# A change to a kernel

A Trainium2 kernel in Tile. Each change is traced through the code before it is run; then its result is given, and at the end why.

## The inputs

From the reference program:

~~~python
D_MODEL = 1024
BATCH = 1
SEQ = 2048
DEPTH = 2
MEM_LEN = 256
MIX_W = D_MODEL
GROUP_W = MIX_W // 4
N_FOX_HEADS = 4
N_SB_HEADS = 4
N_MLA_HEADS = 4
N_MEM_HEADS = 4
HEAD_DIM = GROUP_W // 4
MLA_Q_RANK = 256
MLA_KV_RANK = 128
MLA_NOPE = HEAD_DIM
MLA_ROPE = 32
MLA_V = GROUP_W // N_MLA_HEADS
ROPE_THETA = 10000.0
BLOCK_Q = 128
LN_EPS = 1e-5
RMS_EPS = 1e-6
FOX_FORGET_BIAS_INIT = 3.0
DEEPNORM_ALPHA = (2 * DEPTH) ** 0.25
DEEPNORM_BETA = (8 * DEPTH) ** -0.25
SPLIT_SIZES = (GROUP_W, GROUP_W, GROUP_W, N_FOX_HEADS,
               GROUP_W, GROUP_W, GROUP_W,
               MLA_Q_RANK, MLA_KV_RANK, MLA_ROPE,
               GROUP_W,
               MIX_W)
IN_COLS = sum(SPLIT_SIZES)
kernel_name = 'hybrid_fox_stickbreak_mla_memory_deepnorm'
_drawn_inputs = setup_inputs
def setup_inputs(seed: int = 0) -> dict:
    key = jax.random.key(seed)
    ks = jax.random.split(key, 18)
    f32 = jnp.float32
    nrm = lambda k, shape: jax.random.normal(k, shape, f32)
    return {
        'x': nrm(ks[0], (BATCH, SEQ, D_MODEL)),
        'mem': nrm(ks[1], (BATCH, MEM_LEN, D_MODEL)),
        'ln_in_g': 1.0 + 0.02 * nrm(ks[2], (D_MODEL,)),
        'ln_in_b': 0.02 * nrm(ks[3], (D_MODEL,)),
        'mem_ln_g': 1.0 + 0.02 * nrm(ks[4], (D_MODEL,)),
        'mem_ln_b': 0.02 * nrm(ks[5], (D_MODEL,)),
        'w_in': nrm(ks[6], (DEPTH, D_MODEL, IN_COLS)) * D_MODEL ** -0.5,
        'b_forget': FOX_FORGET_BIAS_INIT + 0.1 * nrm(ks[7], (DEPTH, N_FOX_HEADS)),
        'mla_q_norm_g': 1.0 + 0.02 * nrm(ks[8], (DEPTH, MLA_Q_RANK)),
        'w_mla_q_up': nrm(ks[9], (DEPTH, MLA_Q_RANK, N_MLA_HEADS * (MLA_NOPE + MLA_ROPE))) * MLA_Q_RANK ** -0.5,
        'mla_kv_norm_g': 1.0 + 0.02 * nrm(ks[10], (DEPTH, MLA_KV_RANK)),
        'w_mla_kv_up': nrm(ks[11], (DEPTH, MLA_KV_RANK, N_MLA_HEADS * (MLA_NOPE + MLA_V))) * MLA_KV_RANK ** -0.5,
        'w_mem_kv': nrm(ks[12], (DEPTH, D_MODEL, 2 * GROUP_W)) * D_MODEL ** -0.5,
        'w_out': nrm(ks[13], (DEPTH, MIX_W, D_MODEL)) * (MIX_W ** -0.5 * DEEPNORM_BETA),
        'ln_g': 1.0 + 0.02 * nrm(ks[14], (DEPTH, D_MODEL)),
        'ln_b': 0.02 * nrm(ks[15], (DEPTH, D_MODEL)),
    }
def setup_inputs(seed=0):
    import zlib
    import numpy as np
    out = dict(_drawn_inputs(seed))
    spreads = {}
    factors = {'mem': 3.798,
     'ln_in_g': 2.77,
     'ln_in_b': 2.906,
     'mem_ln_g': 8.0,
     'mem_ln_b': 8.0,
     'b_forget': 64.0,
     'mla_q_norm_g': 8.0,
     'w_mla_q_up': 3.846,
     'mla_kv_norm_g': 8.0,
     'w_mla_kv_up': 3.198,
     'w_mem_kv': 3.494}
    for name, (base, spread) in spreads.items():
        noise = np.random.default_rng([zlib.crc32(name.encode()), seed]).standard_normal(out[name].shape)
        drawn = base * np.exp(spread * noise) if base else spread * noise
        out[name] = __import__('jax').numpy.asarray(drawn.astype(out[name].dtype))
    for name, factor in factors.items():
        out[name] = (out[name] * factor).astype(out[name].dtype)
    return out
~~~

## The kernel

This version passes the check below. Parts that the changes do not touch are left out, as marked.

~~~python
import math
from contextlib import ExitStack
import concourse.bass as bass
import concourse.tile as tile
from concourse import bass_isa, mybir
from concourse.masks import make_identity
from concourse._compat import with_exitstack
F16 = mybir.dt.float16
BF16 = mybir.dt.bfloat16
F32 = mybir.dt.float32
I32 = mybir.dt.int32
AF = mybir.ActivationFunctionType
ALU = mybir.AluOpType
AX = mybir.AxisListType
D = 1024
S = 2048
DEPTH = 2
MEM = 256
P = 128
KC = D // P
NT = S // P
NCH = S // 512
# ... lines 23 to 26 left out
MLA_SCALE = 96.0 ** -0.5
EXPM = 0x7F800000
NEG = -1.0e38
C_Q = {"fox": 0, "sb": 772, "mem": 1956}
C_K = {"fox": 256, "sb": 1028}
# ... lines 32 to 42 stand in the diff
                  w_in, b_forget, mla_q_norm_g, w_mla_q_up, mla_kv_norm_g, w_mla_kv_up, w_mem_kv,
                  w_out, ln_g, ln_b, cos_t, sin_t, cs_d, out):
    nc = tc.nc
    x = x[0]
    mem = mem[0]
    out = out[0]
    def pool(name, bufs, space=None):
        if space is None:
            return ctx.enter_context(tc.tile_pool(name=name, bufs=bufs))
        return ctx.enter_context(tc.tile_pool(name=name, bufs=bufs, space=space))
    cp = pool("cp", 1)
    hp = pool("hp", NCH)
    kp = pool("kp", 5)
# ... lines 56 to 68 stand in the diff
    sm2 = pool("sm2", 2)
    scp = pool("scp", 1)
    ps_s = pool("ps_s", 2, bass.MemoryType.PSUM)
    ps_o = pool("ps_o", 1, bass.MemoryType.PSUM)
    ps_p = pool("ps_p", 2, bass.MemoryType.PSUM)
    ps_g = pool("ps_g", 1, bass.MemoryType.PSUM)
    dr = pool("dr", 1, bass.MemoryType.DRAM)
    V, A, G, T = nc.vector, nc.scalar, nc.gpsimd, nc.tensor
    dma = nc.sync.dma_start
    dmaT = nc.sync.dma_start_transpose
    uid = [0]
    def nm(s):
        uid[0] += 1
        return f"{s}_{uid[0]}"
# ... lines 83 to 86 left out
    masks = {}
    for kind, base in (("c", 0), ("s", -1)):
        m = cp.tile([P, P], BF16, name="mask_" + kind)
# ... lines 90 to 100 stand in the diff
        V.tensor_scalar(bound, bound, 2.0 ** -90, None, op0=ALU.max)
        V.tensor_scalar(s.bitcast(I32), bound.bitcast(I32), EXPM, EXPM, op0=ALU.bitwise_and, op1=ALU.bitwise_xor)
        V.tensor_scalar(u.bitcast(I32), bound.bitcast(I32), EXPM, None, op0=ALU.bitwise_and)
        V.tensor_scalar(s, s, 2.0 ** 13, None, op0=ALU.mult)
        V.tensor_scalar(u, u, 2.0 ** -14, None, op0=ALU.mult)
        return s, u
    def absmax(dst, src):
        V.tensor_reduce(dst, src, axis=AX.X, op=ALU.max, apply_absolute_value=True)
    def allmax(m, n):
        r = smp.tile([P, 8], F32, name=nm("am"), tag="am", bufs=4)
        G.partition_all_reduce(r[:, :n], m[:, :n], P, bass_isa.ReduceOp.max)
        return r
# ... lines 113 to 135 stand in the diff
        m = smp.tile([P, 8], F32, name=nm("gb"), tag="gb", bufs=4)
        absmax(m[:, 0:1], g)
        if b is None:
            V.tensor_scalar(m[:, 2:3], m[:, 0:1], f, None, op0=ALU.mult)
        else:
            absmax(m[:, 1:2], b)
            V.tensor_scalar(m[:, 2:3], m[:, 0:1], m[:, 1:2], f, op0=ALU.add, op1=ALU.mult)
        return pow2(m[:, 2:3])
# ... lines 144 to 146 left out
        V.tensor_scalar(y.bitcast(I32), v.bitcast(I32), 1, None, op0=ALU.logical_shift_right)
        V.tensor_scalar(y.bitcast(I32), y.bitcast(I32), -1.0, float(0x5F3759DF), op0=ALU.mult, op1=ALU.add)
        for _ in range(4):
# ... lines 150 to 153 left out
    def granule(name, shape=(P, 1024), dt=F32):
        return sbp.tile(list(shape), dt, name=nm(name), tag="sb")
# ... lines 156 to 168 left out
        for t, xt in enumerate(xs):
# ... lines 170 to 176 left out
        for t, xt in enumerate(xs):
            V.scalar_tensor_tensor(xt, xt, mv[:, 0, t:t + 1], gb[0], op0=ALU.subtract, op1=ALU.mult)
            V.scalar_tensor_tensor(xt, xt, mv[:, 1, t:t + 1], gb[1], op0=ALU.mult, op1=ALU.add)
    def to_T(xt, dst, pool_lo):
        hi, lo, both = hl_tile(D)
        A.copy(hi, xt)
        (G if pool_lo else V).tensor_tensor(lo, xt, hi, op=ALU.subtract)
        dmaT(dst, both)
    def mm3(ps, lw, rw, first=True, last=True):
        n = len(lw)
        for k in range(n):
            (lh, ll), (rh, rl) = lw[k], rw[k]
# ... lines 189 to 215 stand in the diff
        dma(memTd, mt2)
        return s, u
    def scores(kind, h, i, b, qs, ks, qr, kr):
        n = min(1024, (i + 1) * P - 1024 * b)
        ps = ps_s.tile([P, 1024], F32, name=nm("s"), tag="s")
        subs = [(c, min(512, n - 512 * (c - 2 * b))) for c in (2 * b, 2 * b + 1) if n > 512 * (c - 2 * b)]
        j = i % 4
        npass = 3 if kind == "mla" else 2
# ... lines 224 to 244 left out
        t = phl.tile([P, 2048], F16, name=nm("hl"), tag="phl")
# ... lines 246 to 248 left out
    def softmax_tile(kind, h, i, j, qs, ks, qr, kr, fb, sc, nsc, su):
        sm = smp.tile([P, 8], F32, name=nm("sm"), tag="sm", bufs=12)
        nb = i // 8 + 1
        n_all = (i + 1) * P
        at = []
        for b in range(nb):
# ... lines 255 to 260 left out
            at.append(t)
        if nb == 2:
            V.tensor_tensor(sm[:, 0:1], sm[:, 0:1], sm[:, 1:2], op=ALU.max)
        V.tensor_scalar(sm[:, 2:3], sm[:, 0:1], nsc, LN_TOP, op0=ALU.mult, op1=ALU.add)
        col = h * 4 + i % 4
        for b, t in enumerate(at):
            A.activation(t, t, AF.Exp, scale=sc, bias=sm[:, 2:3], accum_out=su[:, b, col:col + 1])
        def half(b, pt):
# ... lines 269 to 279 stand in the diff
        carry = [None]
        def half(b, pt):
            ps, n = scores("sb", h, i, b, qs, ks, None, None)
            keep, w = granule("kp")[:, :n], granule("sg")[:, :n]
            A.activation(keep, ps[:, :n], AF.Sigmoid, scale=nsc)
            A.activation(w, ps[:, :n], AF.Sigmoid, scale=sc)
            cy = TOP if carry[0] is None else carry[0]
            V.tensor_tensor_scan(keep[:, ::-1], keep[:, ::-1], keep[:, ::-1], cy, op0=ALU.mult, op1=ALU.bypass)
            G.tensor_scalar(w[:, n - 1:n], w[:, n - 1:n], cy, 1.0, op0=ALU.mult, op1=ALU.mult)
            G.tensor_tensor(w[:, :n - 1], w[:, :n - 1], keep[:, 1:n], op=ALU.mult)
            if b:
                ct = smp.tile([P, 8], F32, name=nm("cy"), tag="cy", bufs=8)
                V.tensor_copy(ct[:, 0:1], keep[:, 0:1])
                carry[0] = ct[:, 0:1]
            hi, lo, both = hl_tile(n)
            A.copy(hi, w)
# ... lines 296 to 311 stand in the diff
        A.copy(dst, other)
        V.tensor_tensor(dst, own, dst, op=ALU.add)
    def emit_g(og, sg, dst):
        G.tensor_tensor(og, og, sg, op=ALU.mult)
        for u in range(2):
            src = og[:, u * 256:(u + 1) * 256]
            gh = op.tile([P, 2, 256], F16, name=nm("gh"), tag="gh")
            A.copy(gh[:, 0], src)
            G.tensor_tensor(gh[:, 1], src, gh[:, 0], op=ALU.subtract)
            dma(dst[:, :, u * 256:(u + 1) * 256], gh)
# ... lines 322 to 335 stand in the diff
        def hops(c, kcs=range(KC)):
# ... lines 337 to 361 stand in the diff
            absmax(m[:, 0:1], rawt.rearrange("p k n -> p (k n)"))
            b = allmax(m, 1)
            s4, u4 = pow2(b[:, 0:1])
            w4 = kp.tile([P, 2, KC, 36], F16, name=nm("w4"), tag="k")
            split(w4[:, 0], w4[:, 1], rawt, s4)
            uu = sc_tile(2)
            V.tensor_scalar(uu[:, 0:1], u1, u_h, None, op0=ALU.mult)
            V.tensor_scalar(uu[:, 1:2], u3, u_h, None, op0=ALU.mult)
# ... lines 370 to 417 stand in the diff
                    for w, o, n in ((w1, 0, 128), (w2, 128, 128), (w3, 256, 128), (w4, 384, 36)):
# ... lines 419 to 424 stand in the diff
                ssv = ss.rearrange("p (t a) -> p a t", a=2)
                V.tensor_scalar(ssv[:, 0], ssv[:, 0], 1.0 / 256, RMS_EPS, op0=ALU.mult, op1=ALU.add)
                V.tensor_scalar(ssv[:, 1], ssv[:, 1], 1.0 / 128, RMS_EPS, op0=ALU.mult, op1=ALU.add)
# ... lines 428 to 444 stand in the diff
                dma(cst[:, 0], cos_t[:, 4 * c:4 * c + 4])
                dma(cst[:, 1], sin_t[:, 4 * c:4 * c + 4])
                cb, sb_ = cst[:, 0], cst[:, 1]
                rt = stp.tile([P, 4, 4, 16], F32, name=nm("rrt"), tag="hilo")
                V.tensor_tensor(rt[:, :, 0], x1, cb, op=ALU.mult)
                V.tensor_tensor(rt[:, :, 1], x2, sb_, op=ALU.mult)
                V.tensor_tensor(rt[:, :, 2], x1, sb_, op=ALU.mult)
                V.tensor_tensor(rt[:, :, 3], x2, cb, op=ALU.mult)
# ... lines 453 to 460 stand in the diff
                dmaT(krT, kt.rearrange("p t d -> p (t d)"))
                dma(krd[:, 4 * c:4 * c + 4], krT)
                pf = ps_p.tile([P, 512], F32, name=nm("pf"), tag="p")
                for t in range(4):
                    T.transpose(pf[0:4, t * P:(t + 1) * P], kf[:, t, 32:36], id_f)
# ... lines 466 to 499 stand in the diff
            dv = vt.rearrange("p t h d -> p (t h) d")
            A.activation(dv[:, :, 0:64], src, AF.Copy, scale=E20)
            V.scalar_tensor_tensor(dv[:, :, 64:128], src, E20, dv[:, :, 0:64], op0=ALU.mult, op1=ALU.subtract)
            return vt
        def forget():
            f_all = ptp.tile([4, S], F32, name=nm("fall"), tag="pt")
            dma(f_all, fld)
            bf = scp.tile([4, 1], F32, name=nm("bf"), tag=nm("bf"))
            dma(bf, b_forget[l].rearrange("(h o) -> h o", o=1))
            A.activation(f_all, f_all, AF.Identity, bias=bf)
            t = ptp.tile([4, S], F32, name=nm("ft"), tag="pt")
            A.activation(t, f_all, AF.Abs)
            A.activation(t, t, AF.Exp, scale=-1.0)
            A.activation(t, t, AF.Ln, bias=1.0)
            V.scalar_tensor_tensor(f_all, f_all, 0.0, t, op0=ALU.min, op1=ALU.subtract)
            V.tensor_tensor_scan(f_all, f_all, f_all, 0.0, op0=ALU.add, op1=ALU.bypass)
# ... lines 516 to 539 stand in the diff
                (wq,), sq, uq = wprep([W[:, C_Q[kind] + p * P:C_Q[kind] + (p + 1) * P]])
                S_q, U_q = S_of(sq, uq, s_h, u_h)
                if kind == "mem":
                    (wk,), sk, uk = wprep([w_mem_kv[l][:, p * P:(p + 1) * P]])
                    (wv,), sv, uv = wprep([w_mem_kv[l][:, 256 + p * P:256 + (p + 1) * P]])
                    sx, ux = s_m, u_m
                else:
                    (wk,), sk, uk = wprep([W[:, C_K[kind] + p * P:C_K[kind] + (p + 1) * P]])
                    (wv,), sv, uv = wprep([W[:, C_V[kind] + p * P:C_V[kind] + (p + 1) * P]])
                    sx, ux = s_h, u_h
                S_k, U_k = S_of(sk, uk, sx, ux)
# ... lines 551 to 557 stand in the diff
                V.tensor_scalar(isc, S_q, S_k, -8.0, op0=ALU.mult, op1=ALU.mult)
                if p == 0:
                    forget()
                f2 = stp.tile([32, P], F32, name=nm("f2"), tag="hilo")
# ... lines 562 to 564 left out
            if kind == "mem":
# ... lines 566 to 569 left out
                ps = ps_p.tile([P, 512], F32, name=nm("pk"), tag="p")
                mm3(ps[:, :MEM], wops(wk), mo)
                km = kp.tile([P, 2, 512], F16, name=nm("k"), tag="k")
                stack(ps, E20, km, MEM)
                vm = vp.tile([P, 4, 2, P], F16, name=nm("v"), tag="v")
                ps = ps_p.tile([P, 512], F32, name=nm("pv"), tag="p")
                for t in range(2):
                    mm3(ps[:, t * P:(t + 1) * P], [(a[:, t * P:(t + 1) * P], b[:, t * P:(t + 1) * P]) for a, b in mo], wops(wv))
                src = ps[:, :256].rearrange("p (a d) -> p a d", d=64)
# ... lines 579 to 603 stand in the diff
                    if kind != "mem":
                        ps = ps_p.tile([P, 512], F32, name=nm("pk"), tag="p")
                        mm3(ps, wops(wk), hops(c))
                        kst = kp.tile([P, 2, 512], F16, name=nm("k"), tag="k")
                        stack(ps, E20, kst)
                        ks.append(kst)
                    ps = ps_p.tile([P, 512], F32, name=nm("pq"), tag="p")
                    mm3(ps, wops(wq), hops(c))
                    q_stack(ps, E20, qs)
                    if kind != "mem":
                        ps = ps_p.tile([P, 512], F32, name=nm("pv"), tag="p")
# ... lines 615 to 624 stand in the diff
                for h in range(2):
                    o = ps_o.tile([P, 512], F32, name=nm("o"), tag="o")
                    if kind == "mem":
                        ps = ps_s.tile([P, 1024], F32, name=nm("s"), tag="s")
                        for j in range(4):
                            for v in range(2):
                                T.matmul(ps[:, j * 256:(j + 1) * 256], qs[:, h, v, j * P:(j + 1) * P], km[:, h, :MEM],
# ... lines 632 to 640 left out
                        hl = phl.tile([P, 2, 4, MEM], F16, name=nm("hl"), tag="phl")
                        A.copy(hl[:, 0], pe)
                        (G if h else V).tensor_tensor(hl[:, 1], pe, hl[:, 0], op=ALU.subtract)
                        pt = ptp.tile([P, 2, 4, 2, P], F16, name=nm("pt"), tag="pt")
                        dmaT(pt.rearrange("p a j k q -> p (a j k) q"), hl.rearrange("p a j n -> p (a j n)"))
                        for n, (a, k) in enumerate(((0, 0), (1, 0), (1, 1), (0, 1))):
                            r0, r1 = (64 * k, 64 * k + 64) if a else (0, 128)
# ... lines 648 to 657 left out
                    for g in (2 * c, 2 * c + 1):
                        nb = (2 * g + 1) // 8 + 1
# ... lines 660 to 677 left out
                        for b, sq in zip(bs, seq):
                            pt = ptp.tile([P, 32, P], F16, name=nm("pt"), tag="pt")
                            kb = [min(8, 2 * g + 1 + j - 8 * b) for j in range(2)]
                            for f in halves:
                                f(b, pt)
                            for a, k in sq:
                                j0 = 0 if k <= 2 * g else 1
                                r0, r1 = (64 * (k % 2), 64 * (k % 2) + 64) if a else (0, 128)
                                n += 1
                                T.matmul(o[r0:r1, oc + j0 * P:oc + 256], vs[k // 4][:, k % 4, h, 0:r1 - r0],
                                         pcol(pt, a, k % 8, kb, j0),
# ... lines 689 to 740 stand in the diff
        if not last:
# ... lines 742 to 748 stand in the diff
        gcs = load_gc(0)
        for c2 in range(NT // 2):
            gc, ys = gcs, []
            for t in range(2):
                ts_ = slice((2 * c2 + t) * P, (2 * c2 + t + 1) * P)
                yt = granule("yt")
# ... lines 755 to 778 left out
        V.tensor_scalar(al, u, ALPHA, None, op0=ALU.mult)
# ... lines 780 to 785 left out
        A.activation(yt, yt, AF.Copy, scale=al)
# ... lines 787 to 789 left out
    hT = [None] * NCH
    ah = dr.tile([S, D], F32, name="ah0")
    for t2 in range(NT // 2):
        xs = [granule("xt") for _ in range(2)]
        for t in range(2):
            dma(xs[t], x[(2 * t2 + t) * P:(2 * t2 + t + 1) * P, :])
        layer_norm(xs, gb)
        for t in range(2):
# ... lines 798 to 804 stand in the diff
_INS = ['x', 'mem', 'ln_in_g', 'ln_in_b', 'mem_ln_g', 'mem_ln_b', 'w_in', 'b_forget', 'mla_q_norm_g',
        'w_mla_q_up', 'mla_kv_norm_g', 'w_mla_kv_up', 'w_mem_kv', 'w_out', 'ln_g', 'ln_b']
_OUTS = [((1, 2048, 1024), 'float32')]
def _rope_tables():
# ... lines 809 to 811 left out
    ang = np.arange(S, dtype=np.float32)[:, None] * inv[None, :]
# ... lines 813 to 818 left out
def kernel(**inputs):
# ... lines 820 to 828 left out
    for name, a in named:
        arrays[name] = a
        args.append(nc.dram_tensor(name, a.shape, _mybir.dt.from_np(a.dtype), kind="ExternalInput").ap())
    for i, (shape, dtype) in enumerate(_OUTS):
        dt = _mybir.dt.from_np(_np.dtype(dtype))
        args.append(nc.dram_tensor(f"out_{i}_dram", shape, dt, kind="ExternalOutput").ap())
# ... lines 835 to 839 left out
~~~

## The check

Each version is built for the chip and then run in the instruction-level simulator with its race detector on. The run must end, and the outputs must be finite and agree with the reference within bounds. A version can fail by a data race, a semaphore race, a deadlock, NaN or inf, wrong values, a read of memory that it has not written, or a refusal by the build. The simulator fills memory that was never written with NaN and refuses most reads of bytes that still belong to an earlier tile. Tile gives a tile its slot at its first write; tiles of one tag take their slots in the order in which the code first writes them, while other ready work may be reordered; a deadlock over slots is found when the kernel is built.

## Change 1, to the kernel above

~~~diff
--- before.py
+++ after.py
@@ -32,11 +32,10 @@
 C_V = {"fox": 512, "sb": 1284}
 C_F, C_CQ, C_KR, C_G = 768, 1540, 1924, 2212
 E20 = 2.0 ** -20
+NSC = 480
 TOP = 2.0 ** 15
 LN_TOP = 15.0 * math.log(2.0)
-HI_V = False
-LO_G = lambda j, b: j or b
-PAIRS = [("sb", 0), ("sb", 1), ("fox", 0), ("fox", 1), ("mla", 0), ("mla", 1), ("mem", 0), ("mem", 1)]
+PLAN = [["sb0"], ["sb1", "lat"], ["fox0"], ["fox1"], ["mla0", "mem0"], ["mla1", "mem1"]]
 KCOF = {"fox": 0, "sb": 2, "mla": 4, "mem": 6}
 @with_exitstack
 def hybrid_kernel(ctx: ExitStack, tc: tile.TileContext, x, mem, ln_in_g, ln_in_b, mem_ln_g, mem_ln_b,
@@ -56,13 +55,12 @@
     vp = pool("vp", 5)
     qp = pool("qp", 2)
     stp = pool("stp", 2)
-    rawp = pool("rawp", 2)
-    wp = pool("wp", 3)
-    wgp = pool("wgp", 1)
-    ptp = pool("ptp", 4)
-    sbp = pool("sbp", 8)
+    rawp = pool("rawp", 4)
+    wp = pool("wp", 6)
+    ptp = pool("ptp", 2)
+    sbp = pool("sbp", 9)
     phl = pool("phl", 3)
-    gp = pool("gp", 1)
+    gp = pool("gp", 2)
     zp = pool("zp", 1)
     op = pool("op", 1)
     smp = pool("smp", 12)
@@ -90,11 +88,11 @@
         G.memset(m, 0.0)
         G.affine_select(m, m, pattern=[[-1, P]], compare_op=ALU.is_ge, fill=NEG, base=base, channel_multiplier=1)
         masks[kind] = m
-    sc_all = scp.tile([P, 240], F32, name="sc_all")
+    sc_all = scp.tile([P, NSC], F32, name="sc_all")
     sc_at = [0]
     def sc_tile(n=1):
         sc_at[0] += n
-        assert sc_at[0] <= 240
+        assert sc_at[0] <= NSC
         return sc_all[:, sc_at[0] - n:sc_at[0]]
     def pow2(bound, n=1):
         s, u = sc_tile(n), sc_tile(n)
@@ -113,23 +111,26 @@
     def split(hi, lo, src, s, eng=0):
         A.activation(hi, src, AF.Copy, scale=s)
         V.scalar_tensor_tensor(lo, src, s, hi, op0=ALU.mult, op1=ALU.subtract)
-    def wprep(srcs, n=P, pool_=None):
+    def raw_tile():
+        return rawp.tile([P, 512], F32, name=nm("raw"), tag="raw")
+    def wprep(srcs):
         raws, res = [], []
         m = smp.tile([P, 8], F32, name=nm("wm"), tag="wm", bufs=4)
         for j, src in enumerate(srcs):
-            r = rawp.tile([P, KC, n], F32, name=nm("raw"), tag="raw")
-            dma(r, src.rearrange("(k p) n -> p k n", p=P))
-            absmax(m[:, j:j + 1], r.rearrange("p k n -> p (k n)"))
-            raws.append(r)
-        if len(srcs) > 1:
-            V.tensor_reduce(m[:, 7:8], m[:, :len(srcs)], axis=AX.X, op=ALU.max)
-            b = allmax(m[:, 7:8], 1)
-        else:
-            b = allmax(m, 1)
+            for a in range(2):
+                r = raw_tile()
+                dma(r.rearrange("p (k n) -> p k n", n=P), src[a * 512:(a + 1) * 512].rearrange("(k p) n -> p k n", p=P))
+                absmax(m[:, 2 * j + a:2 * j + a + 1], r)
+                raws.append(r)
+        n = len(raws)
+        V.tensor_reduce(m[:, 7:8], m[:, :n], axis=AX.X, op=ALU.max)
+        b = allmax(m[:, 7:8], 1)
         s, u = pow2(b[:, 0:1])
-        for r in raws:
-            w = (pool_ or wp).tile([P, 2, KC, n], F16, name=nm("w"), tag="w")
-            split(w[:, 0], w[:, 1], r, s)
+        for j in range(len(srcs)):
+            w = wp.tile([P, 2, KC, P], F16, name=nm("w"), tag="w")
+            for a in range(2):
+                split(w[:, 0, a * 4:a * 4 + 4], w[:, 1, a * 4:a * 4 + 4],
+                      raws[2 * j + a].rearrange("p (k n) -> p k n", n=P), s)
             res.append(w)
         return res, s, u
     def bound_gb(g, b, f):
@@ -189,27 +190,25 @@
             T.matmul(ps, lh, rh, start=(first and k == 0), stop=False)
             T.matmul(ps, lh, rl, start=False, stop=False)
             T.matmul(ps, ll, rh, start=False, stop=(last and k == n - 1))
-    def hilo(ps, s, rows=P, n=512):
-        t = stp.tile([P, 2, 512], F16, name=nm("hilo"), tag="hilo")
-        A.activation(t[:rows, 0, :n], ps, AF.Copy, scale=s)
-        V.scalar_tensor_tensor(t[:rows, 1, :n], ps, s, t[:rows, 0, :n], op0=ALU.mult, op1=ALU.subtract)
-        return t
     def stack(ps, s, dst, n=512):
         for h in range(2):
             src = ps[h * 64:(h + 1) * 64, :n]
-            A.activation(dst[0:64, h, :n], src, AF.Copy, scale=s)
-            V.scalar_tensor_tensor(dst[64:128, h, :n], src, s, dst[0:64, h, :n], op0=ALU.mult, op1=ALU.subtract)
+            sh = s if isinstance(s, float) else s[h * 64:(h + 1) * 64]
+            A.activation(dst[0:64, h, :n], src, AF.Copy, scale=sh)
+            V.scalar_tensor_tensor(dst[64:128, h, :n], src, sh, dst[0:64, h, :n], op0=ALU.mult, op1=ALU.subtract)
     def q_stack(ps, s, dst):
         stack(ps, s, dst[:, :, 0])
         dma(dst[0:64, :, 1], dst[64:128, :, 0])
         dma(dst[64:128, :, 1], dst[0:64, :, 0])
+    def wops(w):
+        return [(w[:, 0, k], w[:, 1, k]) for k in range(KC)]
     memTd = dr.tile([P, 2, KC, MEM], F16, name="memTd")
     def mem_prologue():
         gb, s, u = load_gb(mem_ln_g, mem_ln_b)
         mt2 = ptp.tile([P, 2, KC, MEM], F16, name=nm("memT"), tag="pt")
         mt = [mt2[:, 0], mt2[:, 1]]
         for t in range(2):
-            xt = rawp.tile([P, D], F32, name=nm("mx"), tag="raw")
+            xt = granule("mx")
             dma(xt, mem[t * P:(t + 1) * P])
             layer_norm([xt], gb)
             to_T(xt, mt2[:, :, :, t * P:(t + 1) * P], True)
@@ -269,11 +268,8 @@
             t = at[b]
             n = min(1024, n_all - 1024 * b)
             hi, lo, both = hl_tile(n)
-            if HI_V and j:
-                V.tensor_copy(hi, t)
-            else:
-                A.copy(hi, t)
-            (G if LO_G(j, b) else V).tensor_tensor(lo, t, hi, op=ALU.subtract)
+            A.copy(hi, t)
+            (G if j else V).tensor_tensor(lo, t, hi, op=ALU.subtract)
             emit_T(both, n, pt, j)
         return half
     def stick_tile(h, i, j, qs, ks, sc, nsc):
@@ -296,16 +292,33 @@
             V.tensor_tensor(lo, w, hi, op=ALU.subtract)
             emit_T(both, n, pt, j)
         return half
-    def norm_gate(sg, su, nb):
+    def gate_sig(w, u, c, hops_c):
+        ps = ps_g.tile([P, 512], F32, name=nm("pg"), tag="g")
+        mm3(ps, wops(w), hops_c)
+        sg = gp.tile([P, 512], F32, name=nm("sg"), tag="sg")
+        A.activation(sg, ps, AF.Sigmoid, scale=u)
+        V.scalar_tensor_tensor(sg, ps, 2.0 ** -50, sg, op0=ALU.mult, op1=ALU.mult)
+        return sg
+    def gate_exp(w, nu, c, hops_c):
+        ps = ps_g.tile([P, 512], F32, name=nm("pg"), tag="g")
+        mm3(ps, wops(w), hops_c)
+        sg = gp.tile([P, 512], F32, name=nm("sg"), tag="sg")
+        A.activation(sg, ps, AF.Exp, scale=nu)
+        z = zp.tile([P, 512], F32, name=nm("z"), tag="z")
+        V.tensor_scalar(z, ps, 2.0 ** -35, None, op0=ALU.mult)
+        return sg, z
+    def norm_gate(sg, z, su, nb):
         if nb == 2:
             V.tensor_tensor(su[:, 0], su[:, 0], su[:, 1], op=ALU.add)
-        V.reciprocal(su[:, 0], su[:, 0])
         rx = stp.tile([P, 4, 2, 64], F32, name=nm("rx"), tag="hilo")
         A.copy(rx, su[:, 0].rearrange("p (h t o) -> p t h o", h=2, o=1).broadcast_to([P, 4, 2, 64]))
         rb = ps_g.tile([P, 512], F32, name=nm("rb"), tag="g")
         for t in range(4):
             T.transpose(rb[:, t * P:(t + 1) * P], rx[:, t].rearrange("p h d -> p (h d)"), id_f)
+        V.tensor_scalar(sg, sg, 2.0 ** 100, 1.0, op0=ALU.min, op1=ALU.add)
         V.tensor_tensor(sg, sg, rb, op=ALU.mult)
+        V.reciprocal(sg, sg)
+        V.tensor_tensor(sg, sg, z, op=ALU.mult)
     def half_sum(o, og, h):
         own, other = (o[h * 64:(h + 1) * 64], o[64 - h * 64:128 - h * 64])
         dst = og[h * 64:(h + 1) * 64]
@@ -322,14 +335,10 @@
     def layer(l, hT, s_h, u_h, s_m, u_m, ah):
         gd = dr.tile([KC, P, 2, S], F16, name=f"gd{l}")
         fds = dr.tile([2, 2, S], F32, name=f"fds{l}")
-        qd = dr.tile([2, P, 2, S], F16, name=f"qd{l}")
-        kd = dr.tile([2, P, 2, S], F16, name=f"kd{l}")
-        rd = dr.tile([2, 64, 2, S], F16, name=f"rd{l}")
-        vd = dr.tile([2, NCH, P, 4, 2, P], F16, name=f"vd{l}")
+        ctd = dr.tile([NCH, P, 3, 2, 512], F16, name=f"ctd{l}")
         krd = dr.tile([P, NT, P], F16, name=f"krd{l}")
         fd = dr.tile([4, S], F32, name=f"fd{l}")
         fld = dr.tile([4, S], F32, name=f"fld{l}")
-        zd = dr.tile([KC, P, S], F32, name=f"zd{l}")
         U_G = sc_tile(8)
         W = w_in[l]
         info = {}
@@ -337,25 +346,22 @@
             return [(hT[c][:, 0, k, :], hT[c][:, 1, k, :]) for k in kcs]
         def htile(c, t):
             return [(hT[c][:, 0, k, t * P:(t + 1) * P], hT[c][:, 1, k, t * P:(t + 1) * P]) for k in range(KC)]
-        def wops(w):
-            return [(w[:, 0, k], w[:, 1, k]) for k in range(KC)]
         def S_of(s, u, s_x, u_x):
             S_, U_ = sc_tile(), sc_tile()
             V.tensor_scalar(S_, s, s_x, E20, op0=ALU.mult, op1=ALU.mult)
             V.tensor_scalar(U_, u, u_x, 2.0 ** 20, op0=ALU.mult, op1=ALU.mult)
             return S_, U_
         def latent():
-            lat = ptp.tile([P, S], F32, name=nm("lat"), tag="pt")
-            gqk = lat[:, 1024:1024 + 384].rearrange("p (a b) -> p a b", a=3)
-            dma(gqk[:, 0:2].rearrange("p a b -> p (a b)"), mla_q_norm_g[l].partition_broadcast(P))
-            dma(gqk[:, 2], mla_kv_norm_g[l].partition_broadcast(P))
-            s_cq, u_cq = bound_gb(gqk[:, 0:2].rearrange("p a b -> p (a b)"), None, 16.0)
-            s_ck, u_ck = bound_gb(gqk[:, 2], None, 16.0)
-            V.tensor_scalar(gqk[:, 0:2], gqk[:, 0:2], s_cq, None, op0=ALU.mult)
-            V.tensor_scalar(gqk[:, 2], gqk[:, 2], s_ck, None, op0=ALU.mult)
+            gqk = raw_tile()[:, :384]
+            dma(gqk[:, 0:256], mla_q_norm_g[l].partition_broadcast(P))
+            dma(gqk[:, 256:384], mla_kv_norm_g[l].partition_broadcast(P))
+            s_cq, u_cq = bound_gb(gqk[:, 0:256], None, 16.0)
+            s_ck, u_ck = bound_gb(gqk[:, 256:384], None, 16.0)
+            V.tensor_scalar(gqk[:, 0:256], gqk[:, 0:256], s_cq, None, op0=ALU.mult)
+            V.tensor_scalar(gqk[:, 256:384], gqk[:, 256:384], s_ck, None, op0=ALU.mult)
             (w1, w2), s1, u1 = wprep([W[:, C_CQ:C_CQ + P], W[:, C_CQ + P:C_CQ + 2 * P]])
             (w3,), s3, u3 = wprep([W[:, C_CQ + 2 * P:C_CQ + 3 * P]])
-            rawt = rawp.tile([P, KC, 36], F32, name=nm("raw"), tag="raw")
+            rawt = raw_tile()[:, :288].rearrange("p (k n) -> p k n", n=36)
             dma(rawt[:, :, 0:32], W[:, C_KR:C_KR + 32].rearrange("(k p) n -> p k n", p=P))
             dma(rawt[:, :, 32:36], W[:, C_F:C_F + 4].rearrange("(k p) n -> p k n", p=P))
             m = smp.tile([P, 8], F32, name=nm("wm"), tag="wm", bufs=4)
@@ -370,48 +376,12 @@
             S_kr, U_kr = S_of(s4, u4, s_h, u_h)
             u_f = sc_tile()
             V.tensor_scalar(u_f, u4, u_h, None, op0=ALU.mult)
-            rq = rawp.tile([P, 2, 4, 96], F32, name=nm("raw"), tag="raw")
-            dma(rq, w_mla_q_up[l].rearrange("(k p) (h d) -> p k h d", p=P, d=96))
-            m = smp.tile([P, 8], F32, name=nm("wm"), tag="wm", bufs=4)
-            absmax(m[:, 0:1], rq.rearrange("p k h d -> p (k h d)"))
-            b = allmax(m, 1)
-            s5, u5 = pow2(b[:, 0:1])
-            wq = lat.bitcast(F16)[:, 0:2048].rearrange("p (a k c n) -> p a k c n", a=2, k=2, c=2)
-            for k in range(2):
-                for p in range(2):
-                    for src, dst in (
-                        (rq[:, k, 2 * p:2 * p + 2, 0:64], lambda a: wq[:, a, k, p, 0:128].rearrange("q (h d) -> q h d", h=2)),
-                        (rq[:, k, 2 * p:2 * p + 2, 64:96], lambda a: wq[:, a, k, p, 128:192].rearrange("q (h d) -> q h d", h=2)),
-                        (rq[:, k, 2 * p:2 * p + 2, 80:96], lambda a: wq[:, a, k, p, 192:256].rearrange("q (h d) -> q h d", h=2)[:, :, 0:16]),
-                        (rq[:, k, 2 * p:2 * p + 2, 64:80], lambda a: wq[:, a, k, p, 192:256].rearrange("q (h d) -> q h d", h=2)[:, :, 16:32]),
-                    ):
-                        split(dst(0), dst(1), src, s5)
-            rk = rawp.tile([P, 4, 2, 64], F32, name=nm("raw"), tag="raw")
-            dma(rk, w_mla_kv_up[l].rearrange("p (h t d) -> p h t d", h=4, t=2))
-            m = smp.tile([P, 8], F32, name=nm("wm"), tag="wm", bufs=4)
-            absmax(m[:, 0:1], rk.rearrange("p h t d -> p (h t d)"))
-            b = allmax(m, 1)
-            s6, u6 = pow2(b[:, 0:1])
-            wk = lat.bitcast(F16)[:, 2816:3840].rearrange("p (a t h d) -> p a t h d", a=2, t=2, h=4)
-            for t in range(2):
-                split(wk[:, 0, t], wk[:, 1, t], rk[:, :, t], s6)
-            S_q, U_q = S_of(s5, u5, s_cq, u_cq)
-            S_kn, U_kn = S_of(s6, u6, s_ck, u_ck)
-            S_c, a_n, a_r, sc, nsc = (sc_tile() for _ in range(5))
-            V.tensor_tensor(S_c, S_kn, S_kr, op=ALU.min)
-            V.tensor_scalar(a_n, S_c, U_kn, E20, op0=ALU.mult, op1=ALU.mult)
-            V.tensor_scalar(a_r, S_c, U_kr, E20, op0=ALU.mult, op1=ALU.mult)
-            V.tensor_tensor(sc, U_kn, U_kr, op=ALU.max)
-            V.tensor_scalar(sc, sc, U_q, MLA_SCALE, op0=ALU.mult, op1=ALU.mult)
-            V.tensor_scalar(nsc, sc, -1.0, None, op0=ALU.mult)
-            info["mla"] = (sc, nsc)
-            info["mla_v"] = U_kn
+            info["lat"] = (s_cq, u_cq, s_ck, u_ck, S_kr, U_kr)
             for c in range(NCH):
                 raws = [granule("craw", (P, 2, 384)) for _ in range(2)]
                 raw = [raws[t // 2][:, t % 2] for t in range(4)]
                 kf = op.tile([P, 4, 36], F32, name=nm("kf"), tag="kf")
                 ss = smp.tile([P, 8], F32, name=nm("ss"), tag="ss", bufs=4)
-                junk = phl.tile([P, 256], F32, name=nm("junk"), tag="phl")
                 for t in range(4):
                     ps = ps_p.tile([P, 512], F32, name=nm("pl"), tag="p")
                     ho = htile(c, t)
@@ -419,6 +389,7 @@
                         mm3(ps[:, o:o + n], ho, [(w[:, 0, k], w[:, 1, k]) for k in range(KC)])
                     A.copy(raw[t], ps[:, :384])
                     A.copy(kf[:, t], ps[:, 384:420])
+                    junk = stp.tile([P, 256], F32, name=nm("junk"), tag="hilo")
                     A.activation(junk, ps[:, 0:256], AF.Square, scale=uu[:, 0:1], accum_out=ss[:, 2 * t:2 * t + 1])
                     A.activation(junk[:, :128], ps[:, 256:384], AF.Square, scale=uu[:, 1:2],
                                  accum_out=ss[:, 2 * t + 1:2 * t + 2])
@@ -428,17 +399,19 @@
                 rsqrt(ss, 8)
                 V.tensor_scalar(ssv[:, 0], ssv[:, 0], uu[:, 0:1], None, op0=ALU.mult)
                 V.tensor_scalar(ssv[:, 1], ssv[:, 1], uu[:, 1:2], None, op0=ALU.mult)
-                cT2 = ptp.tile([P, 4, 2, 3, P], F16, name=nm("cT"), tag="pt")
-                cT = [cT2[:, :, 0], cT2[:, :, 1]]
+                cT = ptp.tile([P, 3, 2, 512], F16, name=nm("cT"), tag="pt")
                 for t in range(4):
                     V.scalar_tensor_tensor(raw[t][:, 0:256], raw[t][:, 0:256], ss[:, 2 * t:2 * t + 1],
-                                           gqk[:, 0:2].rearrange("p a b -> p (a b)"), op0=ALU.mult, op1=ALU.mult)
+                                           gqk[:, 0:256], op0=ALU.mult, op1=ALU.mult)
                     V.scalar_tensor_tensor(raw[t][:, 256:384], raw[t][:, 256:384], ss[:, 2 * t + 1:2 * t + 2],
-                                           gqk[:, 2], op0=ALU.mult, op1=ALU.mult)
-                    hl = phl.tile([P, 2, 384], F16, name=nm("chl"), tag="phl")
-                    A.copy(hl[:, 0], raw[t])
-                    V.tensor_tensor(hl[:, 1], raw[t], hl[:, 0], op=ALU.subtract)
-                    dmaT(cT2[:, t].rearrange("p a b q -> p (a b) q"), hl.rearrange("p a n -> p (a n)"))
+                                           gqk[:, 256:384], op0=ALU.mult, op1=ALU.mult)
+                    hl = phl.tile([P, 3, 2, P], F16, name=nm("chl"), tag="phl")
+                    rv = raw[t].rearrange("p (b n) -> p b n", b=3)
+                    A.copy(hl[:, :, 0], rv)
+                    V.tensor_tensor(hl[:, :, 1], rv, hl[:, :, 0], op=ALU.subtract)
+                    dmaT(cT.rearrange("p b a s -> p (b a) s")[:, :, t * P:(t + 1) * P],
+                         hl.rearrange("p b a n -> p (b a n)"))
+                dma(ctd[c], cT)
                 kt = phl.tile([P, 4, P], F16, name=nm("krt"), tag="phl")
                 x1, x2 = kf[:, :, 0:16], kf[:, :, 16:32]
                 cst = op.tile([P, 2, 4, 16], F32, name=nm("cst"), tag="gh")
@@ -453,8 +426,8 @@
                 V.tensor_tensor(rt[:, :, 0], rt[:, :, 0], rt[:, :, 1], op=ALU.subtract)
                 V.tensor_tensor(rt[:, :, 1], rt[:, :, 2], rt[:, :, 3], op=ALU.add)
                 rr = rt[:, :, 0:2].rearrange("p t a d -> p t (a d)")
-                A.activation(kt[:, :, 0:32], rr, AF.Copy, scale=a_r)
-                V.scalar_tensor_tensor(kt[:, :, 64:96], rr, a_r, kt[:, :, 0:32], op0=ALU.mult, op1=ALU.subtract)
+                A.activation(kt[:, :, 0:32], rr, AF.Copy, scale=E20)
+                V.scalar_tensor_tensor(kt[:, :, 64:96], rr, E20, kt[:, :, 0:32], op0=ALU.mult, op1=ALU.subtract)
                 V.tensor_copy(kt[:, :, 32:64], kt[:, :, 0:32])
                 V.tensor_copy(kt[:, :, 96:128], kt[:, :, 64:96])
                 krT = phl.tile([P, 4, P], F16, name=nm("krT"), tag="phl")
@@ -466,34 +439,74 @@
                 fl = stp.tile([4, 512], F32, name=nm("fl"), tag="hilo")
                 A.activation(fl, pf[0:4], AF.Copy, scale=u_f[0:4])
                 dma(fld[:, c * 512:(c + 1) * 512], fl)
-                cs = gp.tile([P, 512], F32, name=nm("cs"), tag="sg")
-                dma(cs, cs_d[:, c * 512:(c + 1) * 512])
-                def crow(b):
-                    return cT[0][:, :, b, :], cT[1][:, :, b, :]
-                for p in range(2):
-                    ps = ps_p.tile([P, 512], F32, name=nm("pq"), tag="p")
-                    mm3(ps, [(wq[:, 0, k, p, 0:128], wq[:, 1, k, p, 0:128]) for k in range(2)], [crow(0), crow(1)])
-                    t = hilo(ps, E20)
-                    dma(qd[p, :, :, c * 512:(c + 1) * 512], t)
-                    ps = ps_p.tile([P, 512], F32, name=nm("pr"), tag="p")
-                    mm3(ps, [(wq[:, 0, k, p, 128:256], wq[:, 1, k, p, 128:256]) for k in range(2)], [crow(0), crow(1)])
-                    rr12 = phl.tile([64, 2, 512], F32, name=nm("r12"), tag="phl")
-                    r1, r2 = rr12[:, 0], rr12[:, 1]
-                    V.tensor_tensor(r1, ps[0:64], cs[0:64], op=ALU.mult)
-                    V.tensor_tensor(r2, ps[64:128], cs[64:128], op=ALU.mult)
-                    V.tensor_tensor(r1, r1, r2, op=ALU.add)
-                    t = hilo(r1, E20, rows=64)
-                    dma(rd[p, :, :, c * 512:(c + 1) * 512], t[0:64])
-                    ps = ps_p.tile([P, 512], F32, name=nm("pk"), tag="p")
-                    mm3(ps, [tuple(wk[:, a, 0, 2 * p:2 * p + 2].rearrange("q h d -> q (h d)") for a in range(2))], [crow(2)])
-                    t = hilo(ps, a_n)
-                    dma(kd[p, :, :, c * 512:(c + 1) * 512], t)
-                    ps = ps_p.tile([P, 512], F32, name=nm("pv"), tag="p")
-                    for t4 in range(4):
-                        mm3(ps[:, t4 * P:(t4 + 1) * P], [(cT[0][:, t4, 2], cT[1][:, t4, 2])],
-                            [tuple(wk[:, a, 1, 2 * p:2 * p + 2].rearrange("q h d -> q (h d)") for a in range(2))])
-                    vt = v_evac(ps)
-                    dma(vd[p, c], vt)
+                yield
+        def mla_up(p):
+            s_cq, u_cq, s_ck, u_ck, S_kr, U_kr = info["lat"]
+            rq = raw_tile()[:, :384].rearrange("p (k h d) -> p k h d", k=2, h=2)
+            dma(rq.rearrange("p k h d -> p k (h d)"),
+                w_mla_q_up[l][:, p * 192:(p + 1) * 192].rearrange("(k p) n -> p k n", p=P))
+            rk = raw_tile()[:, :256].rearrange("p (h t d) -> p h t d", h=2, t=2)
+            dma(rk.rearrange("p h t d -> p (h t d)"), w_mla_kv_up[l][:, p * 256:(p + 1) * 256])
+            m = smp.tile([P, 8], F32, name=nm("wm"), tag="wm", bufs=4)
+            absmax(m[:, 0:1], rq.rearrange("p k h d -> p (k h d)"))
+            absmax(m[:, 1:2], rk.rearrange("p h t d -> p (h t d)"))
+            b = allmax(m, 2)
+            ss, us = pow2(b[:, 0:2], 2)
+            w = wp.tile([P, 2048], F16, name=nm("w"), tag="w")
+            wq = w[:, 0:1024].rearrange("p (a k n) -> p a k n", a=2, k=2)
+            wk = w[:, 1024:1536].rearrange("p (a t n) -> p a t n", a=2, t=2)
+            for lo, hi, at, d in ((0, 64, 0, 64), (64, 96, 128, 32), (80, 96, 192, 32), (64, 80, 208, 32)):
+                n = hi - lo
+                for k in range(2):
+                    o = at - 192 if at >= 192 else 0
+                    base = min(at, 192)
+                    dst = [wq[:, a, k, base:base + 2 * d].rearrange("p (h d) -> p h d", h=2)[:, :, o:o + n] for a in range(2)]
+                    split(dst[0], dst[1], rq[:, k, :, lo:hi], ss[:, 0:1])
+            for t in range(2):
+                dst = [wk[:, a, t].rearrange("p (h d) -> p h d", h=2) for a in range(2)]
+                split(dst[0], dst[1], rk[:, :, t], ss[:, 1:2])
+            S_q, U_q = S_of(ss[:, 0:1], us[:, 0:1], s_cq, u_cq)
+            S_k, U_k = S_of(ss[:, 1:2], us[:, 1:2], s_ck, u_ck)
+            a_n, a_r, sc, nsc = (sc_tile() for _ in range(4))
+            V.tensor_scalar(a_n, S_kr, U_k, 1.0, op0=ALU.mult, op1=ALU.min)
+            V.tensor_scalar(a_n, a_n, E20, None, op0=ALU.mult)
+            V.tensor_scalar(a_r, S_k, U_kr, 1.0, op0=ALU.mult, op1=ALU.min)
+            V.tensor_scalar(a_r, a_r, E20, None, op0=ALU.mult)
+            V.tensor_tensor(sc, U_k, U_kr, op=ALU.max)
+            V.tensor_scalar(sc, sc, U_q, MLA_SCALE, op0=ALU.mult, op1=ALU.mult)
+            return wq, wk, a_n, a_r, sc, nsc, U_k
+        def mla_chunk(c, wq, wk, a_n, a_r, qs):
+            cT = []
+            for b in range(3):
+                t = raw_tile().bitcast(F16).rearrange("p (a s) -> p a s", a=2)
+                dma(t, ctd[c, :, b])
+                cT.append((t[:, 0], t[:, 1]))
+            ps = ps_p.tile([P, 512], F32, name=nm("pk"), tag="p")
+            mm3(ps, [(wk[:, 0, 0], wk[:, 1, 0])], cT[2:])
+            kst = kp.tile([P, 2, 512], F16, name=nm("k"), tag="k")
+            stack(ps, E20, kst)
+            ps = ps_p.tile([P, 512], F32, name=nm("pq"), tag="p")
+            mm3(ps, [(wq[:, 0, k, 0:128], wq[:, 1, k, 0:128]) for k in range(2)], cT[:2])
+            q_stack(ps, a_n, qs)
+            cs = raw_tile()
+            dma(cs, cs_d[:, c * 512:(c + 1) * 512])
+            ps = ps_p.tile([P, 512], F32, name=nm("pr"), tag="p")
+            mm3(ps, [(wq[:, 0, k, 128:256], wq[:, 1, k, 128:256]) for k in range(2)], cT[:2])
+            V.tensor_tensor(cs, ps, cs, op=ALU.mult)
+            rr = stp.tile([64, 512], F32, name=nm("rr"), tag="hilo")
+            V.tensor_tensor(rr, cs[0:64], cs[64:128], op=ALU.add)
+            qr = wp.tile([P, 2, 512], F16, name=nm("qr"), tag="w")
+            for h in range(2):
+                src = rr[h * 32:(h + 1) * 32]
+                A.activation(qr[0:32, h], src, AF.Copy, scale=a_r[h * 32:(h + 1) * 32])
+                V.scalar_tensor_tensor(qr[32:64, h], src, a_r[h * 32:(h + 1) * 32], qr[0:32, h],
+                                       op0=ALU.mult, op1=ALU.subtract)
+            dma(qr[64:128], qr[0:64])
+            ps = ps_p.tile([P, 512], F32, name=nm("pv"), tag="p")
+            for t in range(4):
+                mm3(ps[:, t * P:(t + 1) * P], [tuple(x[:, t * P:(t + 1) * P] for x in cT[2])],
+                    [(wk[:, 0, 1], wk[:, 1, 1])])
+            return kst, qr, v_evac(ps)
         def v_evac(ps):
             vt = vp.tile([P, 4, 2, P], F16, name=nm("v"), tag="v")
             src = ps.rearrange("p (a d) -> p a d", d=64)
@@ -516,24 +529,18 @@
             dma(fd, f_all)
         U_V = [None] * KC
         u_g8 = sc_tile(8)
-        def gate(kc):
-            w, s, u = wprep([W[:, C_G + kc * P:C_G + (kc + 1) * P]], pool_=wgp)
+        def gate_w(kc):
+            (w,), s, u = wprep([W[:, C_G + kc * P:C_G + (kc + 1) * P]])
             V.tensor_scalar(u_g8[:, kc:kc + 1], u, u_h, None, op0=ALU.mult)
-            def chunk(c):
-                ps = ps_g.tile([P, 512], F32, name=nm("pg"), tag="g")
-                mm3(ps, wops(w[0]), hops(c))
-                z = zp.tile([P, 512], F32, name=nm("z"), tag="z")
-                A.activation(z, ps, AF.Sigmoid, scale=u_g8[:, kc:kc + 1])
-                V.scalar_tensor_tensor(z, ps, 2.0 ** (-50 if kc // 2 == 1 else -35), z, op0=ALU.mult, op1=ALU.mult)
-                dma(zd[kc, :, c * 512:(c + 1) * 512], z)
-            return chunk
+            nu = sc_tile()
+            V.tensor_scalar(nu, u_g8[:, kc:kc + 1], -1.0, None, op0=ALU.mult)
+            return w, nu
         def pair(kind, p):
             kc = KCOF[kind] + p
             ks, vs = [], []
             kr = None
             if kind == "mla":
-                sc, nsc = info["mla"]
-                U_v = info["mla_v"]
+                wq, wk, a_n, a_r, sc, nsc, U_v = mla_up(p)
                 kr = granule("kr", (P, NT, P), F16)
                 dma(kr, krd)
             else:
@@ -551,7 +558,7 @@
                 S_v, U_v = S_of(sv, uv, sx, ux)
                 sc, nsc = sc_tile(), sc_tile()
                 V.tensor_scalar(sc, U_q, U_k, HEAD_SCALE, op0=ALU.mult, op1=ALU.mult)
-                V.tensor_scalar(nsc, sc, -1.0, None, op0=ALU.mult)
+            V.tensor_scalar(nsc, sc, -1.0, None, op0=ALU.mult)
             U_V[kc] = U_v
             if kind == "fox":
                 isc = sc_tile()
@@ -579,25 +586,12 @@
                 dv = vm.rearrange("p t h d -> p (t h) d")[:, 0:4]
                 A.activation(dv[:, :, 0:64], src, AF.Copy, scale=E20)
                 V.scalar_tensor_tensor(dv[:, :, 64:128], src, E20, dv[:, :, 0:64], op0=ALU.mult, op1=ALU.subtract)
-            g0 = gate(kc) if kind == "sb" and p == 0 else None
+            wg, nu = gate_w(kc)
             for c in range(NCH):
                 qs = qp.tile([P, 2, 2, 512], F16, name=nm("q"), tag="q")
                 qr = None
                 if kind == "mla":
-                    sl = slice(c * 512, (c + 1) * 512)
-                    kst = kp.tile([P, 2, 512], F16, name=nm("k"), tag="k")
-                    qr = wp.tile([P, 2, 512], F16, name=nm("qr"), tag="w")
-                    qv = qd[p].rearrange("(h r) a s -> r h a s", h=2)
-                    kv = kd[p].rearrange("(h r) a s -> r h a s", h=2)
-                    rv = rd[p].rearrange("(h r) a s -> r h a s", h=2)
-                    for a in range(2):
-                        dma(qs[0:64, :, a], qv[:, :, a, sl])
-                        dma(qs[64:128, :, a], qv[:, :, 1 - a, sl])
-                        dma(kst[a * 64:(a + 1) * 64], kv[:, :, a, sl])
-                    for a in range(4):
-                        dma(qr[a * 32:(a + 1) * 32], rv[:, :, a % 2, sl])
-                    vt = vp.tile([P, 4, 2, P], F16, name=nm("v"), tag="v")
-                    dma(vt, vd[p, c])
+                    kst, qr, vt = mla_chunk(c, wq, wk, a_n, a_r, qs)
                     ks.append(kst)
                     vs.append(vt)
                 else:
@@ -615,10 +609,10 @@
                         for t in range(4):
                             mm3(ps[:, t * P:(t + 1) * P], htile(c, t), wops(wv))
                         vs.append(v_evac(ps))
-                if g0 is not None:
-                    g0(c)
-                sg = gp.tile([P, 512], F32, name=nm("sg"), tag="sg")
-                dma(sg, zd[kc, :, c * 512:(c + 1) * 512])
+                if kind == "sb":
+                    sg = gate_sig(wg, u_g8[:, kc:kc + 1], c, hops(c))
+                else:
+                    sg, z = gate_exp(wg, nu, c, hops(c))
                 og = op.tile([P, 512], F32, name=nm("og"), tag="og")
                 if kind != "sb":
                     su = smp.tile([P, 2, 8], F32, name=nm("su"), tag="su", bufs=4)
@@ -689,52 +683,48 @@
                                          start=(n == 1), stop=(n == total))
                     half_sum(o, og, h)
                 if kind != "sb":
-                    norm_gate(sg, su, 2 if kind != "mem" and c >= 2 else 1)
+                    norm_gate(sg, z, su, 2 if kind != "mem" and c >= 2 else 1)
                 emit_g(og, sg, gd[kc, :, :, c * 512:(c + 1) * 512])
-        for idx, (kind, p) in enumerate(PAIRS):
-            pair(kind, p)
-            if idx == 0:
-                gate_c = gate(KCOF["sb"] + 1)
-                for c in range(NCH):
-                    gate_c(c)
-            if idx == 1:
-                latent()
-                for kind, p in PAIRS[2:]:
-                    gate_c = gate(KCOF[kind] + p)
-                    for c in range(NCH):
-                        gate_c(c)
+                yield
+        for group in PLAN:
+            gens = [latent() if g == "lat" else pair(g[:-1], int(g[-1])) for g in group]
+            for _ in range(NCH):
+                for g in gens:
+                    next(g)
         for kc in range(KC):
             V.tensor_scalar(U_G[:, kc:kc + 1], U_V[kc], u_g8[:, kc:kc + 1], 2.0 ** 35, op0=ALU.mult, op1=ALU.mult)
-        o_at = sc_at[0]
         last = l == DEPTH - 1
         s_n = u_n = None
         if last:
             gb = load_gb(ln_g[l], ln_b[l], False)[0]
         else:
-            sc_at[0] = 16
             gb, s_n, u_n = load_gb(ln_g[l], ln_b[l])
             al = alpha_of(u_n)
-            assert sc_at[0] <= 32
-        mx = smp.tile([P, 8], F32, name=nm("wm"), tag="wm", bufs=4)
+        mx = smp.tile([P, 2, 8], F32, name=nm("wmx"), tag="wmx", bufs=1)
         for k in range(KC):
-            r = rawp.tile([P, D], F32, name=nm("raw"), tag="raw")
-            dma(r, w_out[l][k * P:(k + 1) * P, :])
-            absmax(mx[:, k:k + 1], r)
-        V.tensor_tensor(mx, mx, U_G, op=ALU.mult)
-        V.tensor_reduce(mx[:, 0:1], mx, axis=AX.X, op=ALU.max)
-        b = allmax(mx, 1)
-        sc_at[0] = o_at
+            for a in range(2):
+                r = raw_tile()
+                dma(r, w_out[l][k * P:(k + 1) * P, a * 512:(a + 1) * 512])
+                absmax(mx[:, a, k:k + 1], r)
+        V.tensor_tensor(mx[:, 0], mx[:, 0], mx[:, 1], op=ALU.max)
+        V.tensor_tensor(mx[:, 0], mx[:, 0], U_G, op=ALU.mult)
+        V.tensor_reduce(mx[:, 1, 0:1], mx[:, 0], axis=AX.X, op=ALU.max)
+        b = allmax(mx[:, 1], 1)
         s_o, u_o = pow2(b[:, 0:1])
         fk = sc_tile(8)
         V.tensor_scalar(fk, U_G, s_o, None, op0=ALU.mult)
         wo = []
         for k in range(KC):
-            r = rawp.tile([P, D], F32, name=nm("raw"), tag="raw")
-            dma(r, w_out[l][k * P:(k + 1) * P, :])
-            if k % 2 == 0:
-                w2 = ptp.tile([P, 2, 2, D], F16, name=nm("wo"), tag="pt")
-            w = w2[:, k % 2]
-            split(w[:, 0], w[:, 1], r, fk[:, k:k + 1])
+            if k < 4:
+                if k % 2 == 0:
+                    w2 = ptp.tile([P, 2, 2, D], F16, name=nm("wo"), tag="pt")
+                w = w2[:, k % 2]
+            else:
+                w = granule("wo", (P, 2, D), F16)
+            for a in range(2):
+                r = raw_tile()
+                dma(r, w_out[l][k * P:(k + 1) * P, a * 512:(a + 1) * 512])
+                split(w[:, 0, a * 512:(a + 1) * 512], w[:, 1, a * 512:(a + 1) * 512], r, fk[:, k:k + 1])
             wo.append(w)
         hTn = None
         ahn = None
@@ -742,7 +732,7 @@
             hTn = [None] * NCH
             ahn = dr.tile([S, D], F32, name=f"ah{l + 1}")
         def load_gc(c2):
-            gc = [granule("gc", (P, KC, 256), F16) for _ in range(2)]
+            gc = [wp.tile([P, KC, 256], F16, name=nm("gc"), tag="w") for _ in range(2)]
             for a in range(2):
                 dma(gc[a], gd[:, :, a, c2 * 256:(c2 + 1) * 256].rearrange("k p t -> p k t"))
             return gc
@@ -798,7 +788,6 @@
             finish_h(xs[t], 2 * t2 + t, al, hT, ah, pool_lo=True)
     s_m, u_m = mem_prologue()
     for l in range(DEPTH):
-        sc_at[0] = 32
         r = layer(l, hT, s_h, u_h, s_m, u_m, ah)
         if r is not None:
             hT, s_h, u_h, ah = r
~~~

### Trace

1. The diff, in order.
 - Constants: `NSC = 480`; `PLAN` replaces `PAIRS`.
 - Pools: `rawp` 2→4, `wp` 3→6, `wgp` removed, `ptp` 4→2, `sbp` 8→9, `gp` 1→2. `sc_all` doubles.
 - `wprep` loads [P,512] half tiles with tag "raw"; all weights, gates included, take tag "w".
 - `stack` accepts a per-partition scale; `hilo` goes; `wops` moves out; `mx` becomes a granule.
 - `softmax_tile` loses two switches. `gate_sig`, `gate_exp` and a new `norm_gate` replace the DRAM gate `zd`.
 - `latent` becomes a generator that writes `ctd`; `mla_up` and `mla_chunk` do the up-projections per pair.
 - `pair` becomes a generator; groups run interleaved by `next(g)`.
 - Output part: `mx` is [P,2,8], `w_out` loads in halves, `wo` is split between "pt" and "sb", `gc` goes to "w". The `sc_at` resets go.

2. Space. A "w" tile is 2·8·128·2 = 4096 B, an old raw tile 4096 B, a new one 2048 B, a "pt" tile 8192 B. The change is raw 8→8 KiB, w 12→24, wg 4→0, pt 32→16, sb +4, sg +2, and `sc_all` +960 B. Net about −1 KiB, so the pools do not outgrow the passing version.

3. Sub-views. `granule("mx")` is [P,1024] fp32, the shape the old raw tile had. `cT` is 3·2·512·2 = 6144 B and fits "pt". `raw_tile().bitcast(F16)` is 1024 halves, viewed as (2, 512), and matches `ctd[c, :, b]`. In `wprep` the row halves `src[a * 512:(a + 1) * 512]` give k = 4a..4a+3, which is what `w[:, 0, a * 4:a * 4 + 4]` takes. These indices agree.

4. Order of the generators. For `["sb1", "lat"]`, the first `next` runs `pair("sb", 1)` through chunk 0 up to `yield`. The next one runs the `latent` prologue and its chunk 0; sb1 chunk 1 follows. So sb1 is still open when the latent weights are made. Does the data order hold across groups? `ctd` and `krd` are filled by the end of group 2, while mla0 begins in group 5, so every byte is written under those names before it is read.

5. Slots of tag "raw" in `latent`: 4. `gqk = raw_tile()[:, :384]` takes the first, written by `dma(gqk[:, 0:256], ...)`. It is read in every chunk by `V.scalar_tensor_tensor(raw[t][:, 0:256], ..., gqk[:, 0:256], ...)`, so it stays until chunk 3 of latent.
 Then `(w1, w2), s1, u1 = wprep([...two slices...])` runs j = 0, 1 and a = 0, 1:
 - j=0, a=0: raw slot two.
 - j=0, a=1: slot three.
 - j=1, a=0: slot four.
 - j=1, a=1: a fifth live tile is wanted.
 Can one of the three raws be released first? Their last readers are the `split` calls, which need `s`. `s` comes from `pow2(b[:, 0:1])`, `b` from `allmax(m[:, 7:8], 1)`, and that from `V.tensor_reduce(m[:, 7:8], m[:, :n], ...)` with n = 4. Column 3 is written by `absmax` of the fourth raw tile. So the fourth load waits for a slot, a slot waits for a split, and the split waits for the fourth load.

6. Could `gqk` give its slot up instead? Its last reads lie after `raw[t]` is produced from matmuls with w1, w2 and w3. w1 and w2 are the very tiles the blocked `wprep` makes. Nothing outside the cycle holds a "raw" slot that could come back: sb1's own `wprep` calls ran earlier in code order and their raws go free after their splits. Later raw tiles come after the blocked one in tag order. This closes the cycle, and reordering of other ready work cannot open it.

7. Tag "w" in the same group, 6 slots. `pair("sb", 1)` holds wq, wk, wv and the `gate_w` tile, and all four are read in chunks 0 to 3. Latent adds w1, w2, w3, which makes 7. For w3 to be written, sb1 would have to finish. Its chunk 1 needs a "p" tile of `ps_p` (2 slots) after the four `pl` tiles of latent chunk 0, each of which contains the w3 matmul `(w3, 256, 128)`. The first two `pl` tiles cannot finish without w3, so the third never gets a slot and chunk 1 never starts. That is a second, independent cycle.

8. Group `["mla0", "mem0"]` on "w": `mla_up`, its wg and qr for chunk 0 make 3, then mem's wq, wk, wv, wg make 7. The seventh waits only for qr of chunk 0, which mla0's own scores release with no help from mem0; wk and wv of mem go after `km` and `vm`. This one drains.

9. Tag "k", 5 slots, in `["sb1", "lat"]`: four `kst` and `w4` make exactly 5. Enough.

10. `norm_gate` algebra: with e = exp(−u·g) capped at 2^100, sg becomes z / ((1 + e)·sum), which is sigmoid times gate over the sum. The softmax `2.0 ** -35` scale is kept in `z`, and "sb" keeps 2^-35 or 2^-50 how? The old code used 2^-50 only for `kc // 2 == 1`, which is sb (KCOF 2), and `gate_sig` uses 2^-50. Consistent.

11. Operand legality. `V.tensor_tensor(rr, cs[0:64], cs[64:128], op=ALU.add)` and the h = 1 calls in `qr` and, with the scale `a_n`, in `stack` take SBUF inputs starting in different quadrants. The Trainium skill's Vector engine page says the compiler back end refuses differing start partitions for `tensor_tensor` and `scalar_tensor_tensor`, and describes a hang hazard. Tile makes later instructions wait for such a pair, so it accepts them when building; whether this check's build goes as far as the back end is not settled by the printed lines. A refusal is possible, not certain.

12. Weighing. The raw-slot cycle of step 5 needs no timing: four raw tiles plus `gqk` in four slots, on every schedule. The "w" cycle of step 7 is behind it. The quadrant operands rank below as an uncertain refusal. The forecast is that the build finds a deadlock over slots in the latent prologue of the second group.

Verdict before the run: it deadlocks (chance of passing: 3 in 100).

### Result

The version deadlocked.

~~~text
DeadlockException: Deadlock detected!
Tile raw_476_3125 (needed by I-3126, InstDMACopy from kernel.py::122) is waiting for a slot of tag 'raw' of pool 'rawp' (bufs=4); all of that tag's slots are held by raw_469_3094, raw_473_3116, raw_474_3119, raw_475_3122.
Tile sg_713_5796 (needed by I-5797, InstActivation from kernel.py::299) is waiting for a slot of tag 'sg' of pool 'gp' (bufs=2); all of that tag's slots are held by sg_521_3858, sg_595_4745.
If the tiles on a line above must be live at the same time, raise bufs= for their tag or give some of them another tag.
  line 824, in kernel: with _tile.TileContext(nc, schedule_with_timeline_sim=True) as tc:
~~~

## Trying a fix

Step 5: raw_469 is likely gqk, and raw_473, raw_474, raw_475 are the first three halves, so raw_476 finds bufs=4 exhausted. The waiting sg_713 is likely downstream. Step 7's seventh "w" tile needs mending too. Moving gqk and w3 to "sb" cures both without enlarging pools.

~~~diff
--- before.py
+++ after.py
@@ -114,5 +114,5 @@
     def raw_tile():
         return rawp.tile([P, 512], F32, name=nm("raw"), tag="raw")
-    def wprep(srcs):
+    def wprep(srcs, in_sb=False):
         raws, res = [], []
         m = smp.tile([P, 8], F32, name=nm("wm"), tag="wm", bufs=4)
@@ -128,5 +128,5 @@
         s, u = pow2(b[:, 0:1])
         for j in range(len(srcs)):
-            w = wp.tile([P, 2, KC, P], F16, name=nm("w"), tag="w")
+            w = granule("w", (P, 2, KC, P), F16) if in_sb else wp.tile([P, 2, KC, P], F16, name=nm("w"), tag="w")
             for a in range(2):
                 split(w[:, 0, a * 4:a * 4 + 4], w[:, 1, a * 4:a * 4 + 4],
@@ -353,5 +353,5 @@
             return S_, U_
         def latent():
-            gqk = raw_tile()[:, :384]
+            gqk = granule("gqk", (P, 384))
             dma(gqk[:, 0:256], mla_q_norm_g[l].partition_broadcast(P))
             dma(gqk[:, 256:384], mla_kv_norm_g[l].partition_broadcast(P))
@@ -361,5 +361,5 @@
             V.tensor_scalar(gqk[:, 256:384], gqk[:, 256:384], s_ck, None, op0=ALU.mult)
             (w1, w2), s1, u1 = wprep([W[:, C_CQ:C_CQ + P], W[:, C_CQ + P:C_CQ + 2 * P]])
-            (w3,), s3, u3 = wprep([W[:, C_CQ + 2 * P:C_CQ + 3 * P]])
+            (w3,), s3, u3 = wprep([W[:, C_CQ + 2 * P:C_CQ + 3 * P]], in_sb=True)
             rawt = raw_tile()[:, :288].rearrange("p (k n) -> p k n", n=36)
             dma(rawt[:, :, 0:32], W[:, C_KR:C_KR + 32].rearrange("(k p) n -> p k n", p=P))
~~~

The double wprep now has all four raw slots, and sb1's four weights plus w1 and w2 fill the six "w" slots exactly. gqk takes 1536 B and w3 4096 B of 4096 B granules, so space is unchanged. Seven of nine "sb" slots remain for keep, sg and craw, whose uses are short. The main risk is a fault the deadlock hid, such as step 11's operands in different quadrants. A pass is more likely than not. Chance of passing: 74 in 100.

The patched version passed the check.

The run confirms that this deadlock over slots is gone; the patched version was not run on a chip. Moving `gqk` cures the fault. "Step 7's seventh "w" tile needs mending too" is false: sb1's gate tile can give up its slot early. The `w3` hunk was not tested alone and is likely unneeded. The patch gives up two of nine "sb" slots during `latent`; `rawp` at 5 would also supply the missing raw slot, at 2048 B more per partition. The printed lines do not show whether it fits.

## Why change 1 failed

The rule is that the tiles of one tag that must be live at once may not outnumber its `bufs`. The message states it, and it follows from the order of the code. Before the change `gqk` lay inside `lat`, tag "pt", and the two sources of `wprep` took one whole raw tile each, which the two slots of `rawp` could hold. The `NSC` and `sc_at` edits do not bear on this deadlock.

On a chip. The build stops while the instructions are being ordered, so no program exists and nothing reaches a chip.

The trace in hindsight. Steps 5 and 6 decided it. Step 7 counts seven "w" tiles rightly, but "a second, independent cycle" is false. sb1's gate weight is read only by `mm3` into `ps_g`, tag "g", which does not wait for tag "p". `gate_sig` frees each "g" tile once `sg` is computed. With two "sg" slots the gates of chunks 1 and 2 can be computed early, and the matmuls of chunk 3 can then run before their own `sg` tile has a slot. The gate weight then has no reader left and can free its "w" slot for w3. The message agrees: later sb1 gate tiles had been written while `latent` stood still, and the one after them waited. So "For w3 to be written, sb1 would have to finish" is false, and so is "chunk 1 never starts". Step 12's "The "w" cycle of step 7 is behind it" falls with step 7. Step 11's doubt about quadrants is settled for this check: those lines stand in the patched version, which passed.

To carry over. When a change splits loads into more tiles of one tag, or moves a long-lived tile to that tag, count the long-lived tiles of the tag plus every load that must arrive before the first release, against `bufs`.
